# A change to a kernel

A Trainium2 kernel in raw Bass. Each change is traced through the code before it is run; then its result is given, and at the end why.

## The inputs

From the reference program:

~~~python
D_MODEL = 1024
BATCH = 1
SEQ = 512
DEPTH = 2
HEAD_DIM = 64
SWA_HEADS = 8
SWA_KV_HEADS = 2
SWA_WINDOW = 128
SWA_BLOCK = SWA_WINDOW
RWKV_HEADS = 8
RWKV_DIM = RWKV_HEADS * HEAD_DIM
RWKV_W_LORA = 64
RWKV_A_LORA = 64
RWKV_G_LORA = 128
RWKV_GN_EPS = 64e-5
NSA_HEADS = 16
NSA_KV_HEADS = 4
CMP_LEN = 32
CMP_STRIDE = 16
CMP_HIDDEN = 256
SEL_LEN = 64
N_SEL = 8
NSA_WINDOW = 256
NSA_QBLOCK = 64
N_BRANCH = 3
D_FF = 2816
CONV_WIDTH = 3
NORM_EPS = 1e-6
N_EVEN = (DEPTH + 1) // 2
N_ODD = DEPTH // 2
SWA_Q_COLS = SWA_HEADS * HEAD_DIM
SWA_KV_COLS = SWA_KV_HEADS * HEAD_DIM
SWA_COLS = SWA_Q_COLS + 2 * SWA_KV_COLS
RWKV_SPLITS = (RWKV_DIM, RWKV_DIM, RWKV_DIM, RWKV_W_LORA, RWKV_A_LORA, RWKV_G_LORA)
RWKV_COLS = sum(RWKV_SPLITS)
HY_COLS = SWA_COLS + RWKV_COLS
HY_OUT = SWA_Q_COLS + RWKV_DIM
NSA_KV_COLS = NSA_KV_HEADS * HEAD_DIM
NSA_SPLITS = (NSA_HEADS * HEAD_DIM,) + (NSA_KV_COLS,) * 6 + (NSA_HEADS * N_BRANCH,)
NSA_COLS = sum(NSA_SPLITS)
DEPTH_2 = 1
def setup_inputs(seed=0):
    out = dict(first_inputs(seed))
    for name, value in second_inputs(seed + 1).items():
        if name != "x":
            out[name + "_2"] = value
    return out
def setup_inputs(seed=0):
    import zlib
    import numpy as np
    out = dict(_drawn_inputs(seed))
    spreads = {}
    factors = {'swa_sinks': 3.041,
     'rwkv_ln_b': 4.396,
     'nsa_cmp_pos_k': 8.0,
     'ffn_conv_b': 6.283,
     'ffn1_norm_pre_2': 3.357,
     'ffn1_norm_post_2': 4.923,
     'mix_norm_post_2': 2.749,
     'rel_bias_table_2': 3.701,
     'lru_b_x_2': 8.0,
     'lru_b_a_2': 23.339,
     'ffn2_norm_pre_2': 4.065,
     'ffn2_norm_post_2': 6.075}
    for name, (base, spread) in spreads.items():
        noise = np.random.default_rng([zlib.crc32(name.encode()), seed]).standard_normal(out[name].shape)
        drawn = base * np.exp(spread * noise) if base else spread * noise
        out[name] = __import__('jax').numpy.asarray(drawn.astype(out[name].dtype))
    for name, factor in factors.items():
        out[name] = (out[name] * factor).astype(out[name].dtype)
    return out
~~~

## The kernel

This version passes the check below. Parts that the changes do not touch are left out, as marked.

~~~python
from contextlib import ExitStack
import numpy as np
import concourse.bass as bass
from concourse import mybir
F32 = mybir.dt.float32
F32R = mybir.dt.float32r
ALU = mybir.AluOpType
ACT = mybir.ActivationFunctionType
AX = mybir.AxisListType
P = 128
T = 512
D = 1024
KD = D // P
D_FF = 2816
KF = D_FF // P
EPS = 1e-6
UB = 8
SLOTS = 6
# ... lines 19 to 24 stand in the diff
    def __init__(self, k, name, parts, banks=None):
        self.banks, self.bank_wait = [], []
        for t in range(len(parts)):
            bank = banks[t % len(banks)] if banks else (k.tiles + t) % BANKS
            self.banks.append(bank)
            self.bank_wait.append(k.last_tile.get(bank, 0))
            k.last_tile[bank] = k.tiles + t + 1
        self.w = k.w[name]
        self.parts = parts
        self.tiles = len(parts)
        self.u0, self.n0 = k.units, k.tiles
        self.at, self.tile_mm = [], []
        self.ends = set()
        b = 0
        blocks = sum(kt for kt, _, _ in parts)
        for kt, _, _ in parts:
# ... lines 41 to 53 left out
    def unit(self, t, kk):
        return self.u0 + (self.at[t] + kk) // UB
# ... lines 56 to 61 left out
class Kit:
# ... lines 63 to 68 left out
        self.phases = []
# ... lines 70 to 72 left out
    def span(self, name, n):
        base = self.counts.get(name, 0)
        self.counts[name] = base + n
        return base
    def v(self, name, t=0, n=1):
        c = self.cols[name]
        return self.vec[:, c + t:c + t + n]
    def bank(self, g, t):
        return self.psum[:, g.banks[t]]
# ... lines 82 to 93 left out
    def dve_prepare(self, dve, upto):
        while self.dve_unit < min(upto, self.units):
            u = self.dve_unit
            dve.wait_ge(self.hi_done, u + 1)
            dve.tensor_tensor(self.w_lo[u % SLOTS][:], self.raw[u % SLOTS][:], self.w_hi[u % SLOTS][:].bitcast(F32),
                              ALU.subtract).then_inc(self.lo_done, 1)
            self.dve_unit += 1
    def act_ahead(self, act, g, t):
        self.act_prepare(act, g.last_unit(t) + 1 + AHEAD)
    def dve_ahead(self, dve, g, t):
        self.dve_prepare(dve, g.last_unit(t) + 1 + AHEAD)
    def weights(self, g, t, kk):
        u, c = g.unit(t, kk), (g.at[t] + kk) % UB * P
        return self.w_hi[u % SLOTS][:, c:c + P], self.w_lo[u % SLOTS][:, c:c + P]
    def wait_bank(self, pe, g, t):
        if g.bank_wait[t]:
            pe.wait_ge(self.bank_free, g.bank_wait[t])
    def pe_block(self, pe, g, t, kk):
        kt, x_hi, x_lo = g.parts[t]
        bank, (hi, lo) = self.bank(g, t), self.weights(g, t, kk)
        if kk == 0:
            self.wait_bank(pe, g, t)
        if kk == 0 or (g.at[t] + kk) % UB == 0:
            pe.wait_ge(self.lo_done, g.unit(t, kk) + 1)
        pe.matmul(bank[:], hi, x_hi[:, kk], start=kk == 0, stop=False)
        pe.matmul(bank[:], hi, x_lo[:, kk], start=False, stop=False)
        mm = pe.matmul(bank[:], lo, x_hi[:, kk], start=False, stop=kk == kt - 1)
        if g.at[t] + kk in g.ends:
            mm.then_inc(self.mm, 1)
    def pe_tile(self, pe, g, t, wait_k=None):
        for kk in range(g.parts[t][0]):
# ... lines 125 to 154 stand in the diff
        for _ in range(n):
            pe.matmul(bank[:, 0:P], self.ones[:], self.ones[:], start=True, stop=True)
    def tile_ready(self, eng, g, t):
        eng.wait_ge(self.mm, g.tile_mm[t])
    def tile_kept(self, eng, g, t):
        eng.wait_ge(self.bank_free, g.n0 + t + 1)
def no_part(*_):
    pass
class Phase:
    def __init__(self, act=no_part, pool=no_part, pe=no_part, dve=no_part):
        self.act, self.pool, self.pe, self.dve = act, pool, pe, dve
class Boundary:
    def __init__(self, k, gain, sem, first=None):
        self.k, self.gain, self.first = k, gain, first
# ... lines 169 to 201 stand in the diff
        dve.wait_ge(self.squared, self.event * KD + t + 1)
        if t == 1:
            dve.tensor_tensor(k.acc[:], k.sq[0][:], k.sq[1][:], ALU.add).then_inc(k.x_summed, 1)
# ... lines 205 to 299 stand in the diff
        sem(f"up_{n}") for n in ("first", "tap1", "tap2", "opened", "scaled", "high", "low"))
    n0 = k.span("up", KF)
    v0 = k.span("up_conv", KF) if conv else 0
    c, h_hi, h_lo, pre = mem.c, mem.h_hi, mem.h_lo, k.sq
    def act(act):
        for p in range(KF):
            k.act_ahead(act, g, 2 * p)
            k.tile_kept(act, g, 2 * p)
            if conv:
                act.activation(c[p % 2][:], pre[p % 2][:], ACT.Identity, bias=k.v(conv + "_b", p),
                               scale=k.v(conv + "_w2", p)).then_inc(first, 1)
            else:
                act.activation(c[p % 2][:], pre[p % 2][:], ACT.Silu).then_inc(opened, 1)
            k.act_ahead(act, g, 2 * p + 1)
# ... lines 314 to 318 left out
    def dve(dve):
        norm.rn_ready(dve)
        for p in range(KF):
            gate, val = k.bank(g, 2 * p), k.bank(g, 2 * p + 1)
            k.dve_ahead(dve, g, 2 * p)
            k.tile_ready(dve, g, 2 * p)
            dve.tensor_tensor(pre[p % 2][:], gate[:], k.rn[:], ALU.mult).then_inc(k.bank_free, 1)
            if conv:
                dve.wait_ge(first, v0 + p + 1)
                dve.scalar_tensor_tensor(out=c[p % 2][:, 1:T], in0=pre[p % 2][:, 0:T - 1], scalar=k.v(conv + "_w1", p),
                                         in1=c[p % 2][:, 1:T], op0=ALU.mult, op1=ALU.add).then_inc(tap1, 1)
                dve.wait_ge(tap1, v0 + p + 1)
                dve.scalar_tensor_tensor(out=c[p % 2][:, 2:T], in0=pre[p % 2][:, 0:T - 2], scalar=k.v(conv + "_w0", p),
                                         in1=c[p % 2][:, 2:T], op0=ALU.mult, op1=ALU.add).then_inc(tap2, 1)
            k.dve_ahead(dve, g, 2 * p + 1)
            dve.wait_ge(opened, n0 + p + 1)
            dve.tensor_tensor(c[p % 2][:], c[p % 2][:], k.rn[:], ALU.mult).then_inc(scaled, 1)
            k.tile_ready(dve, g, 2 * p + 1)
            dve.wait_ge(scaled, n0 + p + 1)
# ... lines 338 to 344 stand in the diff
    g = Product(k, down, plain(KD, KF, mem.h_hi, mem.h_lo))
    return residual(k, g, mem.m, gain_post, gain_next, sem, h_ready), g
HD = 64
CH = 64
TT = T // P
DECAY = float(np.exp(-0.5))
# ... lines 351 to 353 left out
def hybrid_input(k, name, z, keep_scale, mu, mem, sem, norm, const_ready):
    g = Product(k, name, plain(20, KD, k.x_hi, k.x_lo))
    kept, mixed, low, lora, sig, sqk, ssk, normc, lnn, inv, cum, prev, exps, own, rk, bs, bon, b2 = (
        sem(f"rw_{n}") for n in ("kept", "mixed", "low", "lora", "sig", "sqk", "ssk", "normc", "lnn", "inv",
                                 "cum", "prev", "exps", "own", "rk", "bs", "bon", "b2"))
    zr, zk, zv = (z[:, 6 + 4 * j:10 + 4 * j] for j in range(3))
    square = (k.acc, k.r)
    one, two = k.psum[:, 6], k.psum[:, 7]
    def act(act):
        for i in range(20):
# ... lines 364 to 382 left out
            if 10 <= i < 14:
                t = i - 10
                act.wait_ge(normc, t + 1)
                act.activation(mem.a[:, t], mem.a[:, t], ACT.Ln).then_inc(lnn, 1)
                act.wait_ge(lnn, t + 1)
                act.activation(mem.a[:, t], mem.a[:, t], ACT.Exp, scale=-0.5).then_inc(inv, 1)
            if 10 <= i < 14:
                t = i - 10
                act.wait_ge(cum, t + 1)
                act.activation(mem.e1[:, t], mem.l[:, t], ACT.Exp, scale=-DECAY).then_inc(exps, 1)
                act.wait_ge(prev, t + 1)
                act.activation(mem.ld[:, t], mem.ld[:, t], ACT.Exp, scale=-DECAY).then_inc(exps, 1)
                act.wait_ge(exps, 3 * t + 1)
                act.activation(mem.l[:, t], mem.l[:, t], ACT.Exp, scale=DECAY).then_inc(exps, 1)
            if HY_ORDER[i] >= 6:
# ... lines 398 to 404 stand in the diff
                c = slice(t * P, (t + 1) * P)
                if t == 0:
                    pe.wait_ge(mem.loaded, 32)
                    pe.wait_ge(low, 1)
                else:
                    pe.wait_ge(sig, 2 * t)
# ... lines 411 to 517 left out
        self.at = {s: n for n, s in enumerate(self.steps)}
# ... lines 519 to 525 left out
def rwkv_core(k, z, mem, before, sem):
# ... lines 527 to 529 left out
    low, high = slice(0, HD), slice(HD, P)
# ... lines 531 to 540 left out
    def pe(pe):
# ... lines 542 to 549 left out
        def square(db, lhs, rhs):
            for hh in range(8):
                for c in range(2):
                    mm = pe.matmul(db[halves[c], 0, hh * HD:(hh + 1) * HD], block(lhs, c, hh), block(rhs, c, hh), start=True, stop=True)
            mm.then_inc(made, 1)
# ... lines 555 to 765 left out
class RecurrentOut:
    STEPS = (("mean", 0), ("mean", 1), ("var", 0), ("mean", 2), ("var", 1), ("mean", 3), ("var", 2), ("gate", 0), ("var", 3),
             ("gate", 1), ("gate", 2), ("gate", 3))
    def __init__(self, k, mem, before, bonus_done, sem):
        self.k, self.mem, self.before, self.bonus_done = k, mem, before, bonus_done
        self.mean, self.centred, self.squared, self.var, self.root, self.own, self.gated, self.opened, self.high, self.low = (
            sem(f"gn_{n}") for n in ("mean", "centred", "squared", "var", "root", "own", "gated", "opened", "high", "low"))
        self.bank = k.psum[:, 7]
# ... lines 774 to 861 left out
        self.group, self.scores, self.items, self.blocks, self.last = group, scores, items, blocks, last
# ... lines 863 to 865 left out
def paired_attention(k, mem, groups, parts, before, sem, head, guest=None):
    score, low, prob, turned, copied, mixed, taken, own, back, high, lowered = (
        sem(f"pa_{n}") for n in ("score", "low", "prob", "turned", "copied", "mixed", "taken", "own", "back", "high", "lowered"))
    score_bank = ((k.psum[:, 0], k.psum[:, 1]), (k.psum[:, 2], k.psum[:, 3]))
    turn_bank, out_bank = (k.psum[:, 4], k.psum[:, 5]), (k.psum[:, 6],) if guest else (k.psum[:, 6], k.psum[:, 7])
    N, G = len(parts), len(groups)
# ... lines 872 to 874 left out
    ends = {part.group: p for p, part in enumerate(parts) if part.last}
# ... lines 876 to 880 left out
        for n, (_, _, _, place) in enumerate(part.blocks):
# ... lines 882 to 891 left out
    s0, l0, p0 = k.span("pa_score", N), k.span("pa_low", sum(len(x.items) for x in parts)), k.span("pa_prob", sum(len(x.items) for x in parts) + (2 * G if sinks else 0))
    t0, c0 = k.span("pa_turned", sum(len(c) for c in chunks)), k.span("pa_copied", sum(len(c) for c in chunks))
# ... lines 894 to 975 left out
    def act(act):
# ... lines 977 to 979 left out
        def exps(p):
# ... lines 981 to 990 left out
            if sinks:
                for half in range(2):
                    i = base - l0 + half
                    act.activation(mem.es[:, i:i + 1], groups[parts[p].group].sinks[half], ACT.Exp, scale=-1.0,
                                   bias=mem.mn[:, i:i + 1]).then_inc(prob, 1)
# ... lines 996 to 1076 left out
    k.phases.append(Phase(pe=pe, act=act, dve=dve))
def turn_values(k, pieces, before, sem, spread=None):
    turned, kept = sem("values_turned"), sem("values_kept")
    n0 = k.values_turned
# ... lines 1081 to 1083 left out
        for n, (sources, _) in enumerate(pieces):
# ... lines 1085 to 1113 left out
    k.phases.append(Phase(dve=sinks, pool=clear))
    groups, parts = [], []
# ... lines 1116 to 1136 left out
NG, NH = 4, 16
NC = (T - 32) // 16 + 1
# ... lines 1139 to 1141 left out
SEGS, SEG = NG * T // 16, T // 16
def nsa_input(k, z, mem, dram, sem, norm):
    g = Product(k, "nsa_in", plain(21, KD, k.x_hi, k.x_lo))
    hidden, opened, made, kept, gates_turned, gates_open, valid, cleared = (
# ... lines 1146 to 1151 left out
    def act(act):
        for i in range(21):
# ... lines 1154 to 1163 left out
            if i in (7, 13):
# ... lines 1165 to 1171 left out
                for ft in range(2):
                    act.activation(mem.hid[:, s, ft], seg[:, ft], ACT.Gelu_apprx_tanh,
                                   bias=mem.hb[:, s, ft:ft + 1]).then_inc(opened, 1)
            if i == 9:
                act.wait_ge(made, 1)
                for at in (0, NC + T):
                    act.activation(mem.keys[:, :, at:at + NC], two[:, 0:64].rearrange("p (a n) -> p a n", a=2)[:, :, 0:NC],
                                   ACT.Copy).then_inc(kept, 1)
            if i in (10, 12):
                for t in (i - 10, i - 9):
                    act.wait_ge(made, 2 + t)
                    act.activation(mem.vt[t][:].rearrange("p (s v) -> p s v", v=HD + 1)[:, :, 0:HD],
                                   turns[t].rearrange("p (s v) -> p s v", v=HD), ACT.Copy).then_inc(kept, 1)
            if i == 14:
                act.wait_ge(gates_turned, 1)
                act.activation(mem.gates[:], two.rearrange("p (t n) -> p t n", t=TT)[:, :, 0:3 * NH], ACT.Sigmoid).then_inc(gates_open, 1)
            if i == 16:
                act.wait_ge(made, 6)
                act.wait_ge(cleared, 3)
                for half in range(2):
                    r = slice(half * 32, half * 32 + NC)
# ... lines 1193 to 1199 stand in the diff
                if s == 0:
                    pe.wait_ge(loaded_k, 16 * 5)
                    pe.wait_ge(cleared, 5)
                else:
                    pe.wait_ge(loaded_v, 16)
                    pe.wait_ge(kept, 6)
# ... lines 1206 to 1242 left out
    def dve(dve):
        norm.rn_ready(dve)
        for i in range(21):
            k.dve_ahead(dve, g, i)
            if i == 15:
                dve.wait_ge(gates_open, 1)
                g0 = mem.gates[:, 0].rearrange("p (h b) -> p h b", b=3)[:, :, 0]
                dve.tensor_scalar(g0, g0, k.first_block[:, 0:1], None, ALU.mult).then_inc(valid, 1)
            k.tile_ready(dve, g, i)
            f = NSA_ORDER[i]
            out, product, factor = mem.keys[:, f - ZKW, NC:NC + T] if f in (ZKW, ZKW + 1) else z[:, f], k.bank(g, i)[:], k.rn[:]
            if ZKC <= f < ZKC + 4:
                out = out.rearrange("p (b n) -> p n b", b=16)
                product, factor = (x.rearrange("p (n b) -> p n b", b=16) for x in (product, factor))
            dve.scalar_tensor_tensor(out=out, in0=product, scalar=k.v("scale1", f), in1=factor,
                                     op0=ALU.mult, op1=ALU.mult).then_inc(k.bank_free, 1)
    def pool(pool):
# ... lines 1260 to 1262 left out
        for half in range(2):
# ... lines 1264 to 1273 left out
        for s in range(2):
            pool.wait_ge(moved[s], 64)
            last = mem.wide[s][:].rearrange("p (c b n) -> p c b n", c=NG, b=16)[:, NG - 1, :, SEG - 1]
# ... lines 1277 to 1282 left out
    k.phases.append(Phase(act=act, pe=pe, dve=dve, pool=pool))
# ... lines 1284 to 1296 left out
def nsa(k, z, mem, ready, sem, head):
    V, least = HD + 1, 3.0e38
    groups, parts = [], []
    for pair in range(2):
        for j in range(4):
            for t in range(TT):
                w0 = max(t - 2, 0)
                nw, ns = (t - w0 + 1) * P, (t + 1) * P
                first, at_comp, at_local = (0, 0, NC) if t < TT - 1 else (NC + w0 * P, nw, 0)
# ... lines 1306 to 1334 left out
def lru_input(k, name, mem, sem, norm):
    g = Product(k, name, plain(KD, KD, k.x_hi, k.x_lo), range(BANKS))
    first, tap1, tap2, tap3, sp = (sem(f"lru_{n}") for n in ("first", "tap1", "tap2", "tap3", "sp"))
    c = mem.lru_small
    def act(act):
# ... lines 1340 to 1344 left out
        for t in range(KD):
            k.act_ahead(act, g, t)
            k.tile_kept(act, g, t)
            act.activation(mem.xc[:, t], k.sq[t % 2][:], ACT.Identity, bias=k.v("lconv_b", t),
                           scale=k.v("lconv_w3", t)).then_inc(first, 1)
    def dve(dve):
        norm.rn_ready(dve)
        for t in range(KD):
            k.dve_ahead(dve, g, t)
            k.tile_ready(dve, g, t)
            dve.tensor_tensor(k.sq[t % 2][:], k.bank(g, t)[:], k.rn[:], ALU.mult).then_inc(k.bank_free, 1)
            for d, (before, after) in enumerate(((first, tap1), (tap1, tap2), (tap2, tap3)), 1):
                dve.wait_ge(before, t + 1)
                dve.scalar_tensor_tensor(out=mem.xc[:, t, d:T], in0=k.sq[t % 2][:, 0:T - d], scalar=k.v(f"lconv_w{3 - d}", t),
                                         in1=mem.xc[:, t, d:T], op0=ALU.mult, op1=ALU.add).then_inc(after, 1)
        dve.wait_ge(sp, 3)
        dve.tensor_scalar(c[:, 1], k.v("a_param", 0, KD), -1.0, 0.0, ALU.mult, ALU.max).then_inc(sp, 1)
        dve.wait_ge(sp, 4)
        dve.tensor_tensor(c[:, 1], c[:, 1], c[:, 0], ALU.add).then_inc(sp, 1)
# ... lines 1364 to 1370 stand in the diff
        self.k, self.mem, self.source, self.dram = k, mem, source, dram
        self.tap3, self.sp = sem("lru_tap3"), sem("lru_sp")
        self.pair, self.gx, self.ga, self.ex, self.th, self.own, self.q, self.root, self.b, self.h = (
            sem(f"lru_{n}") for n in ("pair", "gx", "ga", "ex", "th", "own", "q", "root", "b", "h"))
        self.picked, self.made, self.written = sem("rel_picked"), sem("rel_made"), sem("rel_written")
        self.ones = sem("dl_ones")
# ... lines 1377 to 1411 left out
    def act(self, act, h):
# ... lines 1413 to 1423 left out
        if h in (9, 16):
# ... lines 1425 to 1427 left out
            first = 0 if h == 9 else 4
# ... lines 1429 to 1433 left out
    def dve(self, dve, h):
        if h == 1:
            mem, half = self.mem, SKEW // 2
            dve.wait_ge(self.picked, 1)
            for j, bank in enumerate((3, 7)):
                dve.tensor_tensor(mem.rv[:, j * half:(j + 1) * half], mem.rmask[:, j * half:(j + 1) * half],
                                  self.k.psum[0:12, bank, 0:half], ALU.subtract).then_inc(self.made, 1)
        if 11 <= h < 15:
            self.squares(dve, h - 11)
# ... lines 1443 to 1481 left out
class Dilated:
    VALUES = {0: 0, 1: 1, 2: 2}
    SCORES = {0: 0, 3: 1, 5: 2, 7: 3}
    TURNS = {3: (0, 0), 5: (1, 0), 6: (1, 1), 8: (2, 0), 9: (2, 1), 10: (3, 0), 11: (3, 1), 12: (3, 2)}
# ... lines 1486 to 1507 left out
    def pe(self, pe, h):
        k, mem, s, z = self.k, self.mem, self.s, self.z
        if h - 1 in self.TURNS:
            t, c = self.TURNS[h - 1]
            n, blocks, first, last = self.chunks[(t, c)]
# ... lines 1513 to 1539 left out
        if h in self.TURNS:
            t, c = self.TURNS[h]
            n, blocks, _, _ = self.chunks[(t, c)]
# ... lines 1543 to 1630 left out
        for half in range(2):
# ... lines 1632 to 1643 left out
    def dve(dve):
        for i in range(g.tiles):
            k.dve_ahead(dve, g, i)
            pieces.dve(dve, 2 * i)
            pieces.dve(dve, 2 * i + 1)
            if s == 1:
                scan.tail_dve(dve, i)
            k.tile_ready(dve, g, i)
            dve.scalar_tensor_tensor(out=mem.z[s % 2][:, i], in0=k.bank(g, i)[:], scalar=k.v("scale2", i), in1=k.rn[:],
                                     op0=ALU.mult, op1=ALU.mult).then_inc(k.bank_free, 1)
    k.phases.append(Phase(act=act, pe=lambda pe: hosted_pe(k, pe, g, pieces), dve=dve, pool=scan.pool if s == 0 else no_part))
# ... lines 1655 to 1657 left out
    opened, product, high, low = (sem(f"rec_{n}") for n in ("opened", "product", "high", "low"))
# ... lines 1659 to 1667 left out
    def dve(dve):
        scan.done(dve)
        for t in range(KD):
            k.dve_ahead(dve, g, t)
            pieces.dve(dve, 2 * t)
            pieces.dve(dve, 2 * t + 1)
            k.tile_ready(dve, g, t)
            dve.tensor_tensor(mem.c[t % 2][:], k.bank(g, t)[:], k.rn[:], ALU.mult).then_inc(k.bank_free, 1)
            dve.wait_ge(opened, t + 1)
            dve.tensor_tensor(k.ht[t % 2][:], mem.c[t % 2][:], mem.h[:, t], ALU.mult).then_inc(product, 1)
            dve.wait_ge(high, t + 1)
            dve.tensor_tensor(mem.rec_lo[:, t], k.ht[t % 2][:], mem.rec_hi[:, t].bitcast(F32), ALU.subtract).then_inc(low, 1)
    k.phases.append(Phase(act=act, pe=lambda pe: hosted_pe(k, pe, g, pieces), dve=dve))
    return lambda eng: eng.wait_ge(low, KD)
def blend(k, mem, attended, recurred, sem):
    at, rec, h = (4, mem.at_hi, mem.at_lo), (KD, mem.rec_hi, mem.rec_lo), (KD, k.x_hi, k.x_lo)
    g = Product(k, "blend", [at, h, rec, h] * KD)
    opened, summed, high, low = (sem(f"bl_{n}") for n in ("opened", "summed", "high", "low"))
# ... lines 1686 to 1701 left out
    def dve(dve):
        for f in range(KD):
            for b in range(2):
                gate = 4 * f + 2 * b + 1
                k.dve_ahead(dve, g, gate)
                k.tile_ready(dve, g, gate)
                dve.tensor_tensor(mem.c[b][:], k.bank(g, gate)[:], k.rn[:], ALU.mult).then_inc(gated, 1)
                dve.wait_ge(opened, 2 * f + b + 1)
                dve.tensor_tensor(k.ht[b][:], mem.c[b][:], k.bank(g, gate - 1)[:], ALU.mult).then_inc(k.bank_free, 2)
            k.tile_kept(dve, g, 4 * f + 3)
            if f:
                dve.wait_ge(low, f)
            dve.tensor_tensor(k.r[:], k.ht[0][:], k.ht[1][:], ALU.add).then_inc(summed, 1)
            dve.wait_ge(high, f + 1)
            dve.tensor_tensor(mem.m_lo[:, f], k.r[:], mem.m_hi[:, f].bitcast(F32), ALU.subtract).then_inc(low, 1)
    k.phases.append(Phase(act=act, pe=pe, dve=dve))
# ... lines 1718 to 1757 left out
def build(nc, dram, cols, ccols, out):
    names = {}
    with ExitStack() as ctx:
        def sem(name):
            if name not in names:
                names[name] = ctx.enter_context(nc.semaphore(name))
            return names[name]
        def sb(name, shape, dt=F32, stack=ctx):
            return stack.enter_context(nc.sbuf_tensor(name, shape, dt))
# ... lines 1767 to 1780 left out
        k.sq = [sb(f"sq{j}", [P, T]) for j in range(2)]
        k.ht = [sb(f"ht{j}", [P, T]) for j in range(2)]
        k.acc, k.ln, k.r, k.rn = (sb(n, [P, T]) for n in ("acc", "ln", "r", "rn"))
        k.ones, k.mean, k.gn_eps, k.keep_scale = sb("ones", [P, P]), sb("mean", [P, P]), sb("gn_eps", [P, 1]), sb("keep_scale", [P, 20])
        k.eps = sb("eps", [P, 1])
# ... lines 1786 to 1790 left out
        k.stat_bank, k.warm_bank = psum[:, 6], psum[:, 7]
        k.raw_in = [sem(f"raw_in{j}") for j in range(SLOTS)]
        k.hi_done, k.lo_done, k.mm, k.bank_free = sem("hi_done"), sem("lo_done"), sem("mm"), sem("bank_free")
        k.x_updated, k.x_hi_done, k.x_lo_done, k.x_summed, k.x_stat = (
            sem(n) for n in ("x_updated", "x_hi_done", "x_lo_done", "x_summed", "x_stat"))
        loaded, loaded_const, set_up, stored = sem("loaded"), sem("loaded_const"), sem("set_up"), sem("stored")
# ... lines 1797 to 1799 left out
        N = Memory()
# ... lines 1801 to 1805 left out
        k.x_hi = sb("x_hi", [P, KD, T], F32R)
        k.x_lo = sb("x_lo", [P, KD, T], F32R)
# ... lines 1808 to 1835 left out
        with ExitStack() as s:
# ... lines 1837 to 1849 left out
            with ExitStack() as s2:
                last = [sb(f"dil_last{j}", [P, T], stack=s2) for j in range(7)]
# ... lines 1852 to 1885 left out
        def wait_x(eng, t):
            if t == 0:
                eng.wait_ge(loaded, 16)
            eng.wait_ge(x_in[t // 2], 32)
        norm = first_norm(k, "mix_pre0", sem, wait_x)
# ... lines 1891 to 1898 left out
        k.phases.append(Phase(act=load_late))
# ... lines 1900 to 1905 left out
        k.phases.append(Phase(pool=clear))
# ... lines 1907 to 1916 left out
        head = EarlyHead(k, g, (4, 5, 6, 7, 0, 1, 2, 3), hybrid_ready)
        swa(k, z0, S, core.done, sem, head, rout)
        norm = residual(k, g, mix_m, "mix_post0", "ffn_pre0", sem, head=head)
        norm, ffn0 = feed_forward(k, "up0", "down0", ffn, norm, "ffn_post0", "mix_pre1", sem, "conv0")
        nsa_in, load_nsa, nsa_ready = nsa_input(k, z1, N, dram, sem, norm)
        g = Product(k, "nsa_out", plain(KD, KD, k.x_hi, k.x_lo), range(BANKS))
        head = EarlyHead(k, g, range(KD), lambda pe, kk: pe.wait_ge(heads_done, 4 + kk + 1))
        nsa(k, z1, N, nsa_ready, sem, head)
        norm = residual(k, g, mix_m, "mix_post1", "ffn_pre1", sem, head=head)
        norm, _ = feed_forward(k, "up1", "down1", ffn, norm, "ffn_post1", "f1_pre", sem, "conv1")
        norm, ffn_end = feed_forward(k, "f1up", "f1down", ffn, norm, "f1_post", "mix_pre2", sem)
# ... lines 1928 to 1935 left out
        k.phases.append(Phase(act=load_lru))
# ... lines 1937 to 1945 left out
        norm = residual(k, g, ffn.m, "mix_post2", "f2_pre", sem, merged_done)
        last, _ = feed_forward(k, "f2up", "f2down", ffn, norm, "f2_post", None, sem)
        block = ctx.enter_context(nc.Block())
        @block.sync
        def _(sp):
            sp.dma_start(vec[:], dram["in_vec"]).then_inc(loaded, 16)
            k.sp_units(sp, 0, SLOTS)
            sp.dma_start(const[:], dram["in_const"]).then_inc(loaded_const, 16)
            sp.dma_start(L0.wa2[:], dram["in_wa2"]).then_inc(L0.loaded, 16)
            sp.dma_start(L0.keep[:], dram["c_keep"]).then_inc(L0.loaded, 16)
            k.sp_units(sp, SLOTS, nsa_in.u0 + SLOTS)
# ... lines 1957 to 1966 stand in the diff
                act.dma_start(k.x[:, t], dram["in_x"][:, t]).then_inc(x_in[t // 2], 16)
# ... lines 1968 to 1977 stand in the diff
                ph.pool(pool)
        @block.tensor
        def _(pe):
            pe.wait_ge(set_up, 4)
            for ph in k.phases:
                ph.pe(pe)
        @block.vector
        def _(dve):
            dve.memset(k.ones[:], 1.0).then_inc(set_up, 1)
            dve.memset(k.mean[:], 1.0 / D).then_inc(set_up, 1)
            dve.memset(k.eps[:], EPS).then_inc(set_up, 1)
# ... lines 1989 to 1999 left out
def kernel(**inputs):
# ... lines 2001 to 2003 left out
    def blocks(w):
        K, N = w.shape
# ... lines 2006 to 2008 left out
    def tiles(w):
        return in_units(blocks(w).reshape(-1, P, P))
    def interleave(u, v):
        K, N = u.shape
# ... lines 2013 to 2053 left out
    half = np.arange(P)[:, None] // HD
# ... lines 2055 to 2070 left out
        c, at = {}, 0
# ... lines 2072 to 2098 left out
~~~

## The check

Each version is built for the chip and then run in the instruction-level simulator with its race detector on. The run must end, and the outputs must be finite and agree with the reference within bounds. A version can fail by a data race, a semaphore race, a deadlock, NaN or inf, wrong values, a read of memory that it has not written, or a refusal by the build. The simulator fills memory that was never written with NaN and refuses most reads of bytes that still belong to an earlier tile.

## Change 1, to the kernel above

~~~diff
--- before.py
+++ after.py
@@ -19,6 +19,8 @@
 AHEAD = 4
 BANKS = 6
 HEADS_OUT = 4
+HALVED = 2
+ALL, TOKENS = slice(0, T), (slice(0, T // 2), slice(T // 2, T))
 LN_EXP = "natural_log_exp_and_others"
 BIG = 1.0e30
 class Product:
@@ -125,30 +127,54 @@
             if wait_k:
                 wait_k(pe, kk)
             self.pe_block(pe, g, t, kk)
-    def pe_head(self, pe, g, event):
+    def pe_half_block(self, pe, g, t, kk, bank, half):
+        kt, x_hi, x_lo = g.parts[t]
+        (hi, lo), c = self.weights(g, t, kk), TOKENS[half]
+        if half == 0:
+            if kk == 0:
+                self.wait_bank(pe, g, t)
+            if kk == 0 or (g.at[t] + kk) % UB == 0:
+                pe.wait_ge(self.lo_done, g.unit(t, kk) + 1)
+        pe.matmul(bank[:, c], hi, x_hi[:, kk, c], start=kk == 0, stop=False)
+        pe.matmul(bank[:, c], hi, x_lo[:, kk, c], start=False, stop=False)
+        mm = pe.matmul(bank[:, c], lo, x_hi[:, kk, c], start=False, stop=kk == kt - 1)
+        if half == 1 and g.at[t] + kk in g.ends:
+            mm.then_inc(self.mm, 1)
+        return mm
+    def pe_head(self, pe, g, norm):
         kt, x_hi, x_lo = g.parts[0]
-        for kk in range(kt + 1):
-            if kk < kt:
-                pe.wait_ge(self.x_hi_done, event * KD + kk + 1)
-                for t in range(HEADS_OUT):
-                    hi, lo = self.weights(g, t, kk)
-                    if kk == 0:
-                        self.wait_bank(pe, g, t)
-                        pe.wait_ge(self.lo_done, g.unit(t, 0) + 1)
-                    pe.matmul(self.bank(g, t)[:], hi, x_hi[:, kk], start=kk == 0, stop=False)
-                    pe.matmul(self.bank(g, t)[:], lo, x_hi[:, kk], start=False, stop=False)
-            if kk == kt:
-                pe.wait_ge(self.x_summed, (event + 1) * (KD - 1))
-                pe.matmul(self.stat_bank[:], self.mean[:], self.acc[:], start=True, stop=True).then_inc(self.x_stat, 1)
-            if kk >= 1:
-                pe.wait_ge(self.x_lo_done, event * KD + kk)
-                for t in range(HEADS_OUT):
-                    hi, _ = self.weights(g, t, kk - 1)
-                    mm = pe.matmul(self.bank(g, t)[:], hi, x_lo[:, kk - 1], start=False, stop=kk == kt)
-                    if kk == kt:
-                        mm.then_inc(self.mm, 1)
-    def pe_normed(self, pe, g, event):
-        self.pe_head(pe, g, event)
+        last = len(norm.pieces) - 1
+        def high(n):
+            kk, c = norm.pieces[n]
+            pe.wait_ge(self.x_hi_done, norm.hi0 + n + 1)
+            for t in range(HEADS_OUT):
+                hi, lo = self.weights(g, t, kk)
+                if n == 0:
+                    self.wait_bank(pe, g, t)
+                    pe.wait_ge(self.lo_done, g.unit(t, 0) + 1)
+                    if t == HEADS_OUT // 2:
+                        norm.last_stat(pe)
+                pe.matmul(self.bank(g, t)[:, c], hi, x_hi[:, kk, c], start=n == 0, stop=False)
+                pe.matmul(self.bank(g, t)[:, c], lo, x_hi[:, kk, c], start=False, stop=False)
+        def low(n):
+            kk, c = norm.pieces[n]
+            pe.wait_ge(self.x_lo_done, norm.lo0 + n + 1)
+            for t in range(HEADS_OUT):
+                hi, _ = self.weights(g, t, kk)
+                mm = pe.matmul(self.bank(g, t)[:, c], hi, x_lo[:, kk, c], start=False, stop=n == last)
+                if n == last:
+                    mm.then_inc(self.mm, 1)
+        for n in range(last + 1):
+            if norm.halved and n == norm.halved:
+                low(n - 1)
+            high(n)
+            if n >= 1 and n != norm.halved:
+                low(n - 1)
+        pe.wait_ge(self.x_summed, (norm.event + 1) * (KD - 1))
+        pe.matmul(self.stat_bank[:], self.mean[:], self.acc[:], start=True, stop=True).then_inc(self.x_stat, 1)
+        low(last)
+    def pe_normed(self, pe, g, norm):
+        self.pe_head(pe, g, norm)
         for t in range(HEADS_OUT, g.tiles):
             self.pe_tile(pe, g, t)
     def warm(self, pe, bank, n):
@@ -169,33 +195,51 @@
         self.event = k.span("boundaries", 1)
         self.term, self.squared, self.root = sem("x_term"), sem("x_squared"), sem("x_root")
         self.next_unit = k.units
-        self.held = k.ht if gain else k.ht + k.sq
-        self.updates = 0 if first else k.span("x_updates", KD)
-        self.terms = 0 if first else k.span("x_terms", KD)
-    def wait_x(self, eng, t):
+        self.halved = 0 if first else HALVED if gain else KD
+        self.pieces = [(t, half) for half in TOKENS for t in range(self.halved)] + [(t, ALL) for t in range(self.halved, KD)]
+        self.held = k.ht if gain else k.ht + k.sq[:1]
+        n = len(self.pieces)
+        self.hi0, self.lo0 = k.span("x_hi", n if gain else 0), k.span("x_lo", n if gain else 0)
+        self.updates = 0 if first else k.span("x_updates", n)
+        self.terms = 0 if first else k.span("x_terms", n)
+    def wait_x(self, eng, n):
         if self.first:
-            self.first(eng, t)
+            self.first(eng, n)
         else:
-            eng.wait_ge(self.k.x_updated, self.updates + t + 1)
+            eng.wait_ge(self.k.x_updated, self.updates + n + 1)
+    def high(self, act, n):
+        k, (t, c) = self.k, self.pieces[n]
+        self.wait_x(act, n)
+        act.activation(k.x_hi[:, t, c], k.x[:, t, c], ACT.Copy, scale=k.v(self.gain, t)).then_inc(k.x_hi_done, 1)
+    def square(self, act, t):
+        k = self.k
+        if t >= 2:
+            act.wait_ge(k.x_summed, self.event * (KD - 1) + max(1, t - 2))
+        act.activation(k.sq[t % 2][:], k.x[:, t], ACT.Square).then_inc(self.squared, 1)
     def act(self, act):
-        k, n0 = self.k, self.event * KD
+        k, late = self.k, self.halved
+        for n in range(late, 2 * late):
+            self.high(act, n)
         for t in range(KD):
-            self.wait_x(act, t)
-            act.activation(k.x_hi[:, t], k.x[:, t], ACT.Copy, scale=k.v(self.gain, t)).then_inc(k.x_hi_done, 1)
+            if t >= late:
+                self.high(act, t + late)
             if t == 0 and self.first:
                 k.act_prepare(act, HEADS_OUT)
-            if t >= 2:
-                act.wait_ge(k.x_summed, self.event * (KD - 1) + max(1, t - 2))
-            act.activation(k.sq[t % 2][:], k.x[:, t], ACT.Square).then_inc(self.squared, 1)
+            if not late:
+                self.square(act, t)
+            elif t >= 1:
+                self.square(act, t - 1)
+        if late:
+            self.square(act, KD - 1)
         k.act_prepare(act, self.next_unit + SLOTS)
         act.wait_ge(k.x_stat, self.event + 1)
         act.activation(k.ln[:], k.stat_bank[:], ACT.Ln, bias=k.eps[:, 0:1]).then_inc(self.root, 1)
         act.wait_ge(self.root, 2 * self.event + 1)
         act.activation(k.rn[:], k.ln[:], ACT.Exp, scale=-0.5).then_inc(self.root, 1)
-    def low(self, dve, t):
-        k = self.k
-        dve.wait_ge(k.x_hi_done, self.event * KD + t + 1)
-        dve.scalar_tensor_tensor(out=k.x_lo[:, t], in0=k.x[:, t], scalar=k.v(self.gain, t), in1=k.x_hi[:, t].bitcast(F32),
+    def low(self, dve, n):
+        k, (t, c) = self.k, self.pieces[n]
+        dve.wait_ge(k.x_hi_done, self.hi0 + n + 1)
+        dve.scalar_tensor_tensor(out=k.x_lo[:, t, c], in0=k.x[:, t, c], scalar=k.v(self.gain, t), in1=k.x_hi[:, t, c].bitcast(F32),
                                  op0=ALU.mult, op1=ALU.subtract).then_inc(k.x_lo_done, 1)
     def add_square(self, dve, t):
         k, s0 = self.k, self.event * (KD - 1)
@@ -205,95 +249,156 @@
         elif t > 1:
             dve.wait_ge(k.x_summed, s0 + t - 1)
             dve.tensor_tensor(k.acc[:], k.acc[:], k.sq[t % 2][:], ALU.add).then_inc(k.x_summed, 1)
-    def update(self, dve, m, t):
-        k = self.k
-        if t >= 4:
-            dve.wait_ge(k.x_updated, self.updates + t - 3)
-        dve.tensor_tensor(self.held[t % len(self.held)][:], m[:, t], k.r[:], ALU.mult).then_inc(self.term, 1)
-    def add(self, dve, t):
-        k = self.k
-        dve.wait_ge(self.term, self.terms + t + 1)
-        dve.tensor_tensor(k.x[:, t], k.x[:, t], self.held[t % len(self.held)][:], ALU.add).then_inc(k.x_updated, 1)
-    def dve(self, dve, m=None):
-        if m is not None:
-            self.update(dve, m, 0)
+    def update(self, dve, m, n):
+        k, (t, c), deep = self.k, self.pieces[n], len(self.held)
+        if n >= deep:
+            dve.wait_ge(k.x_updated, self.updates + n - deep + 1)
+        dve.tensor_tensor(self.held[n % deep][:, c], m[:, t, c], k.r[:, c], ALU.mult).then_inc(self.term, 1)
+    def add(self, dve, n):
+        k, (t, c) = self.k, self.pieces[n]
+        dve.wait_ge(self.term, self.terms + n + 1)
+        dve.tensor_tensor(k.x[:, t, c], k.x[:, t, c], self.held[n % len(self.held)][:, c], ALU.add).then_inc(k.x_updated, 1)
+    def dve(self, dve):
         for t in range(KD):
-            if m is None:
-                self.first(dve, t)
-            else:
-                self.add(dve, t)
-                if t + 1 < KD:
-                    self.update(dve, m, t + 1)
+            self.first(dve, t)
             if t >= 1:
                 self.low(dve, t - 1)
                 self.add_square(dve, t - 1)
-            if t == 0 and self.first:
+            if t == 0:
                 self.k.dve_prepare(dve, HEADS_OUT)
         self.low(dve, KD - 1)
         self.add_square(dve, KD - 1)
         self.k.dve_prepare(dve, self.next_unit + SLOTS)
+    def dve_halved(self, dve, m, second_half, roots):
+        late, n = self.halved, len(self.pieces)
+        roots(dve, 0)
+        for j in range(late):
+            self.update(dve, m, j)
+            self.add(dve, j)
+        for j in range(late - 1):
+            self.low(dve, j)
+        second_half(dve)
+        self.low(dve, late - 1)
+        roots(dve, 1)
+        self.update(dve, m, late)
+        for j in range(late, n):
+            self.add(dve, j)
+            if j + 1 < n:
+                self.update(dve, m, j + 1)
+            if j > late:
+                self.low(dve, j - 1)
+            if j - late > late:
+                self.add_square(dve, j - late - 2)
+        self.low(dve, n - 1)
+        self.add_square(dve, KD - 2)
+        self.add_square(dve, KD - 1)
+        self.k.dve_prepare(dve, self.next_unit + SLOTS)
+    def dve_last(self, dve, m, second_half, roots):
+        roots(dve, 0)
+        for n in range(2 * KD):
+            if n == 1:
+                second_half(dve)
+            if n == KD:
+                roots(dve, 1)
+            self.update(dve, m, n)
+            self.add(dve, n)
     def rn_ready(self, eng):
         eng.wait_ge(self.root, 2 * self.event + 2)
 def first_norm(k, gain, sem, wait_x):
     b = Boundary(k, gain, sem, wait_x)
+    b.last_stat = no_part
     k.phases.append(Phase(act=b.act, dve=b.dve))
     return b
 def residual(k, g, m, gain_post, gain_pre, sem, wait_input=None, head=None):
-    squared, summed, stat, root, kept = (sem(f"post_{n}") for n in ("squared", "summed", "stat", "root", "kept"))
+    squared, summed, stat, root, half_done = (sem(f"post_{n}") for n in ("squared", "summed", "stat", "root", "half_done"))
     e = k.span("post_events", 1)
-    n0, s0 = e * KD, e * (KD - 2)
-    b = Boundary(k, gain_pre, sem) if gain_pre else None
-    last = Boundary(k, None, sem) if not gain_pre else None
+    n0, s0, c0, r0 = e * (KD + 1), e * (KD - 2), 2 * e, 4 * e
+    b = Boundary(k, gain_pre, sem)
+    t, kt = KD - 1, g.parts[KD - 1][0]
+    banks = (k.bank(g, t), k.warm_bank)
     def act(act):
-        for t in range(KD):
-            k.act_ahead(act, g, t)
-            if t == KD - 1:
-                act.preload_act_table_set(LN_EXP)
-            k.tile_ready(act, g, t)
-            if t >= 2:
-                act.wait_ge(summed, s0 + max(1, t - 2))
-            act.activation(k.sq[t % 2][:], k.bank(g, t)[:], ACT.Square).then_inc(squared, 1)
-        act.wait_ge(stat, e + 1)
-        act.activation(k.ln[:], k.stat_bank[:], ACT.Ln, bias=k.eps[:, 0:1]).then_inc(root, 1)
-        act.wait_ge(root, 2 * e + 1)
-        act.activation(k.r[:], k.ln[:], ACT.Exp, scale=-0.5).then_inc(root, 1)
-        if b:
+        for i in range(KD - 1):
+            k.act_ahead(act, g, i)
+            k.tile_ready(act, g, i)
+            if i >= 2:
+                act.wait_ge(summed, s0 + max(1, i - 2))
+            act.activation(k.sq[i % 2][:], k.bank(g, i)[:], ACT.Square).then_inc(squared, 1)
+        k.act_ahead(act, g, t)
+        act.preload_act_table_set(LN_EXP)
+        def half_root(half):
+            c = TOKENS[half]
+            act.wait_ge(stat, c0 + half + 1)
+            act.activation(k.ln[:, c], k.stat_bank[:, c], ACT.Ln, bias=k.eps[:, 0:1]).then_inc(root, 1)
+            act.wait_ge(root, r0 + 2 * half + 1)
+            act.activation(k.r[:, c], k.ln[:, c], ACT.Exp, scale=-0.5).then_inc(root, 1)
+        act.wait_ge(summed, s0 + t - 2)
+        act.wait_ge(half_done, e + 1)
+        act.activation(k.sq[t % 2][:, TOKENS[0]], banks[0][:, TOKENS[0]], ACT.Square).then_inc(squared, 1)
+        half_root(0)
+        if gain_pre:
+            b.high(act, 0)
+        k.tile_ready(act, g, t)
+        act.activation(k.sq[t % 2][:, TOKENS[1]], banks[1][:, TOKENS[1]], ACT.Square).then_inc(squared, 1)
+        if gain_pre:
+            for n in range(1, HALVED):
+                b.high(act, n)
+        half_root(1)
+        if gain_pre:
             b.act(act)
+    def first_stat(pe):
+        pe.wait_ge(squared, n0 + KD)
+        pe.matmul(k.stat_bank[:, TOKENS[0]], k.mean[:], k.sq[t % 2][:, TOKENS[0]], start=False, stop=True).then_inc(stat, 1)
+    def last_stat(pe):
+        pe.wait_ge(squared, n0 + KD + 1)
+        pe.matmul(k.stat_bank[:, TOKENS[1]], k.mean[:], k.sq[t % 2][:, TOKENS[1]], start=False, stop=True).then_inc(stat, 1)
     def pe(pe):
-        for t in range(HEADS_OUT if head else 0, KD - 1):
-            k.pe_tile(pe, g, t, wait_input if t == 0 else None)
-        t, kt = KD - 1, g.parts[KD - 1][0]
-        for kk in range(kt - 1):
-            k.pe_block(pe, g, t, kk)
-        pe.wait_ge(summed, s0 + KD - 2)
-        pe.matmul(k.stat_bank[:], k.mean[:], k.acc[:], start=True, stop=False)
-        k.pe_block(pe, g, t, kt - 1)
-        k.warm(pe, k.warm_bank, 3)
-        pe.wait_ge(squared, n0 + KD)
-        pe.matmul(k.stat_bank[:], k.mean[:], k.sq[t % 2][:], start=False, stop=True).then_inc(stat, 1)
-        k.warm(pe, k.warm_bank, 16)
+        for i in range(HEADS_OUT if head else 0, KD - 1):
+            k.pe_tile(pe, g, i, wait_input if i == 0 else None)
+        at = g.at[t]
+        firsts = [0] + [kk for kk in range(1, kt) if (at + kk) % UB == 0]
+        for first, end in zip(firsts, firsts[1:] + [kt]):
+            for half in range(2):
+                for kk in range(first, end):
+                    if kk == kt - 1 and half == 0:
+                        pe.wait_ge(summed, s0 + KD - 2)
+                        pe.matmul(k.stat_bank[:, TOKENS[0]], k.mean[:], k.acc[:, TOKENS[0]], start=True, stop=False)
+                    if kk == kt - 5 and half == 1:
+                        first_stat(pe)
+                    if kk == kt - 1 and half == 1:
+                        pe.wait_ge(root, r0 + 1)
+                        pe.matmul(k.stat_bank[:, TOKENS[1]], k.mean[:], k.acc[:, TOKENS[1]], start=True, stop=False)
+                    mm = k.pe_half_block(pe, g, t, kk, banks[half], half)
+                    if half == 0 and kk == kt - 1:
+                        mm.then_inc(half_done, 1)
+        if not gain_pre:
+            last_stat(pe)
     def dve(dve):
-        for t in range(KD):
-            k.dve_ahead(dve, g, t)
-            dve.wait_ge(squared, n0 + t + 1)
-            if t == 1:
+        for i in range(KD - 1):
+            k.dve_ahead(dve, g, i)
+            dve.wait_ge(squared, n0 + i + 1)
+            if i == 1:
                 dve.tensor_tensor(k.acc[:], k.sq[0][:], k.sq[1][:], ALU.add).then_inc(summed, 1)
-            elif 1 < t < KD - 1:
-                dve.wait_ge(summed, s0 + t - 1)
-                dve.tensor_tensor(k.acc[:], k.acc[:], k.sq[t % 2][:], ALU.add).then_inc(summed, 1)
-            dve.tensor_scalar(m[:, t], k.bank(g, t)[:], k.v(gain_post, t), None, ALU.mult).then_inc(k.bank_free, 1)
-        dve.wait_ge(k.bank_free, g.n0 + g.tiles)
-        dve.wait_ge(root, 2 * e + 2)
-        if b:
-            b.dve(dve, m)
+            elif i > 1:
+                dve.wait_ge(summed, s0 + i - 1)
+                dve.tensor_tensor(k.acc[:], k.acc[:], k.sq[i % 2][:], ALU.add).then_inc(summed, 1)
+            dve.tensor_scalar(m[:, i], k.bank(g, i)[:], k.v(gain_post, i), None, ALU.mult).then_inc(k.bank_free, 1)
+        k.dve_ahead(dve, g, t)
+        dve.wait_ge(squared, n0 + KD)
+        dve.tensor_scalar(m[:, t, TOKENS[0]], banks[0][:, TOKENS[0]], k.v(gain_post, t), None, ALU.mult)
+        dve.wait_ge(k.bank_free, g.n0 + t)
+        def second_half(dve):
+            dve.wait_ge(squared, n0 + KD + 1)
+            dve.tensor_scalar(m[:, t, TOKENS[1]], banks[1][:, TOKENS[1]], k.v(gain_post, t), None, ALU.mult).then_inc(k.bank_free, 1)
+            dve.wait_ge(k.bank_free, g.n0 + g.tiles)
+        def roots(dve, half):
+            dve.wait_ge(root, r0 + 2 * half + 2)
+        if gain_pre:
+            b.dve_halved(dve, m, second_half, roots)
         else:
-            last.update(dve, m, 0)
-            for t in range(KD):
-                if t + 1 < KD:
-                    last.update(dve, m, t + 1)
-                last.add(dve, t)
+            b.dve_last(dve, m, second_half, roots)
+    b.last_stat = last_stat
     k.phases.append(Phase(act=act, pe=pe, dve=dve))
-    return b or last
+    return b
 def ffn_up(k, name, mem, sem, norm, conv=None):
     g = Product(k, name, plain(2 * KF, KD, k.x_hi, k.x_lo))
     first, tap1, tap2, opened, scaled, high, low = (
@@ -338,7 +443,7 @@
             dve.tensor_tensor(k.ht[p % 2][:], c[p % 2][:], val[:], ALU.mult).then_inc(k.bank_free, 1)
             dve.wait_ge(high, n0 + p + 1)
             dve.tensor_tensor(h_lo[:, p], k.ht[p % 2][:], h_hi[:, p].bitcast(F32), ALU.subtract).then_inc(low, 1)
-    k.phases.append(Phase(act=act, pe=lambda pe: k.pe_normed(pe, g, norm.event), dve=dve))
+    k.phases.append(Phase(act=act, pe=lambda pe: k.pe_normed(pe, g, norm), dve=dve))
     return lambda pe, t: pe.wait_ge(low, n0 + t + 1)
 def feed_forward(k, up, down, mem, norm, gain_post, gain_next, sem, conv=None):
     h_ready = ffn_up(k, up, mem, sem, norm, conv)
@@ -398,7 +503,7 @@
                 k.tile_kept(act, g, i)
                 act.activation(z[:, HY_ORDER[i]], k.sq[i % 2][:], ACT.Identity, scale=keep_scale(HY_ORDER[i])).then_inc(kept, 1)
     def pe(pe):
-        k.pe_head(pe, g, norm.event)
+        k.pe_head(pe, g, norm)
         for i in range(HEADS_OUT, 20):
             if 5 <= i < 9:
                 t = i - 5
@@ -1193,7 +1298,7 @@
                     act.activation(mem.vc[r].rearrange("p (a h v) -> p a h v", a=2, h=2)[:, :, half, 0:HD],
                                    two[r, 0:2 * HD].rearrange("p (a v) -> p a v", a=2), ACT.Copy).then_inc(kept, 1)
     def pe(pe):
-        k.pe_head(pe, g, norm.event)
+        k.pe_head(pe, g, norm)
         for i in range(HEADS_OUT, 21):
             if i in (7, 13):
                 s = (i - 7) // 6
@@ -1364,7 +1469,7 @@
         dve.wait_ge(sp, 5)
         dve.tensor_scalar(c[:, 2], c[:, 1], -8.0, None, ALU.mult).then_inc(sp, 1)
         dve.tensor_scalar(c[:, 3], c[:, 1], -4.0, None, ALU.mult).then_inc(sp, 1)
-    k.phases.append(Phase(act=act, pe=lambda pe: k.pe_normed(pe, g, norm.event), dve=dve))
+    k.phases.append(Phase(act=act, pe=lambda pe: k.pe_normed(pe, g, norm), dve=dve))
     return g
 class Scan:
     def __init__(self, k, mem, source, dram, sem):
@@ -1957,10 +2062,11 @@
             ffn0.finished(sp, k)
             load_nsa(sp)
             k.sp_units(sp, nsa_in.u0 + SLOTS, k.units)
-            for t in range(0, KD, 2):
-                last.wait_x(sp, t)
-                sp.dma_start(out[:, t], k.x[:, t]).then_inc(stored, 16)
-            sp.wait_ge(stored, 16 * KD)
+            for n in range(0, 2 * KD, 2):
+                t, c = last.pieces[n]
+                last.wait_x(sp, n)
+                sp.dma_start(out[:, t, c], k.x[:, t, c]).then_inc(stored, 16)
+            sp.wait_ge(stored, 32 * KD)
         @block.scalar
         def _(act):
             for t in range(KD):
@@ -1968,10 +2074,11 @@
             act.wait_ge(set_up, 4)
             for ph in k.phases:
                 ph.act(act)
-            for t in range(1, KD, 2):
-                last.wait_x(act, t)
-                act.dma_start(out[:, t], k.x[:, t]).then_inc(stored, 16)
-            act.wait_ge(stored, 16 * KD)
+            for n in range(1, 2 * KD, 2):
+                t, c = last.pieces[n]
+                last.wait_x(act, n)
+                act.dma_start(out[:, t, c], k.x[:, t, c]).then_inc(stored, 16)
+            act.wait_ge(stored, 32 * KD)
         @block.gpsimd
         def _(pool):
             for ph in k.phases:
~~~

### Trace

1. The diff, hunk by hunk.
- Constants: `HALVED = 2`, `ALL`, `TOKENS` (0:256, 256:512).
- `Kit`: new `pe_half_block`; `pe_head` walks `norm.pieces` and calls `norm.last_stat`. Banks of g tiles 0–3, `stat_bank` (6), sems `x_hi_done`, `x_lo_done`, `mm`, `x_stat`.
- `Boundary`: pieces, spans `x_hi`, `x_lo`, `x_updates`, `x_terms`; `held` is `k.ht` or `k.ht + k.sq[:1]`; new `high`, `square`, `dve_halved`, `dve_last`.
- `residual`: last tile in two halves, half 0 in `k.bank(g, t)`, half 1 in `warm_bank` (7); `kept` becomes `half_done`; per-event bases 9, 6, 2, 4. The `warm` calls go.
- Callers pass `norm` rather than `norm.event`.
- Output DMAs: 16 half pieces, `32 * KD`.

2. Pieces. With a gain: (0,T0),(1,T0),(0,T1),(1,T1),(2,ALL)…(7,ALL), 10 pieces. First norm: 8 whole pieces. Last: 16. ACT issues `high` 0, then 1, then 2 and 3 (`range(late, 2 * late)`), then `t + late` = 4…9: ten increments in piece order, matching the span. DVE lows go 0, 1, then 2…8 in the loop and 9 after it: ten, in order. `hi0` and `lo0` count correctly after a first event of 8.

3. Does an accumulation group in `pe_head` break with halves in one bank? Only n=0 has `start=n == 0`, on columns 0:256. The Trainium skill's PSUM page states that the first-matmul flag clears the written-bits of the whole 2 KiB bank and not its data, so piece 2's first write to 256:512 with start=False overwrites, and `lo` then adds. Pieces 4–9 add to both. Low order is 0, then 1 before high(2), then 2…9. Each kk and token range gets hi·hi, lo·hi and hi·lo once. `mm` rises once per t at n=9, four in all as before.

4. `stat_bank`. Half 0: start=True with `acc[:, T0]` at half 0, kk=kt-1; then `first_stat` at half 1, kk=kt-5; then half 1 start=True at kk=kt-1. For kt=8, at=56: one segment 0–8, kk=3 then 7. For kt=22, at=154: boundaries kk=6 and 14, last segment 14–22 holds 17 and 21. So half 0's group is closed before the second start clears the bits; its data stays. Could ACT be reading bank 6 when PE writes there? `pe.wait_ge(root, r0 + 1)` follows the half 0 Ln, the only PSUM read; Exp reads `k.ln`. `last_stat` adds to half 1 with its bits set, no start on bank 6 intervening. The later x_stat start waits x_summed, which follows `roots(dve, 1)`, hence after the second Ln.

5. Counts in `residual`. squared: 7 whole plus 2 halves = 9 = KD+1. summed: i=1..6, 6. stat 2. root 4: half 1 waits r0+3 for its Ln and r0+4 for its Exp. half_done is incremented once, by half 0's last matmul; `mm` only by half 1, so no matmul carries both.

6. Weight slots. Could ACT reuse a slot between the halves? `mm` for a unit end rises only when `half == 1 and ... in g.ends`, and segments are cut where `(at + kk) % UB == 0`, so both halves of a unit run before its increment. The lo_done wait at half 0 covers half 1, which follows on the queue.

7. Does PE half 1 still read `x_hi` while `high(0)` overwrites it? For products whose input is x_hi (nsa_out), half 1 reads `x_hi[:, kk, 256:512]`; high(0), low(0) touch columns 0:256 and follow `half_done`, raised after every half 0 block of the single segment (at=56). Pieces 2 and up follow root r0+4, hence PE's `last_stat`, after all of half 1.

8. Deadlock, run by hand. PE ends half 0; ACT squares, `first_stat`, Ln, Exp. DVE roots(0): update 0, add 0, update 1, add 1; ACT high(0); DVE low(0), then second_half waits squared 9. ACT `tile_ready` needs PE half 1, which needs only root r0+1. It runs; ACT squares half 1, high(1). PE enters `pe_head`: high(0) has hi0+1; wait_bank may need bank_free of g's last tile, which second_half raises without `last_stat`. At t=2 `last_stat` runs, ACT half_root(1), DVE roots(1). That closes.

9. Middle of the boundary. DVE j=5: add(5), update(6), low(4), add_square(1). ACT at t=3: high(5) needs add(5); square(2) waits x_summed 1, which add_square(1) gives, needing square(1) from t=2. At j=9: low(8), add_square(5); square(5) follows high(8) and waits 3. Skipping add_square(0) loses no sum, since t=1 adds sq[0] and sq[1]; seven increments remain. square(0) follows piece 3, so x tile 0 is whole.

10. `held`. update(n) waits updates+n-deep+1, exactly add(n-deep). For `last`, depth 3 uses sq[0]; its last reader, the i=6 add, is ordered through summed, PE and root. sq[1] is excluded.

11. An instruction without an increment: `dve.tensor_scalar(m[:, t, TOKENS[0]], ...)`. Its bytes are read at piece 9 (or 7 of the last), and its PSUM bank is rewritten later. Does anything order it? second_half's tensor_scalar, later on the same queue, raises bank_free, and DVE waits `g.n0 + g.tiles`. The skill calls the Vector queue strict FIFO with the next operation held until the pipe empties at the drain, and warns that the drain alone does not make data visible; here a semaphore on the later operation plus many operations stand between. The ordering rests on in-order completion, so some risk stays.

12. Bank 7. Half 1 writes it earlier than `warm` did, by less than one tile. Earlier readers in attention and lru lead to the product's own inputs, where PE waits; parts of that lie in lines left out. Afterwards ACT and DVE reads are serial (`squared, n0 + KD + 1`), and low(1) follows second_half, so later PE users are behind x_lo_done.

13. Tail. Even n on SP, odd on ACT: 16 DMAs × 16 = 256 = 32·8. `last_stat` is issued for the no-gain case. dve_last: second_half at n=1, m[:,7] first read at n=7, roots(1) at n=8.

14. Weighing. No printed line yields a certain fault. The riskiest accesses are the increment-free half write of m, closed by `dve.wait_ge(k.bank_free, g.n0 + g.tiles)`, and the shared-bank starts, closed by `start=n == 0`. The forecast is a pass, with a data race as the likeliest alternative.

Verdict before the run: it passes the check (chance of passing: 76 in 100).

### Result

The version passed the check. It also gave the right result on a Trainium2 chip.

## Why change 1 passed

A near version deadlocked:

~~~text
DeadlockException: Deadlock detected!
simulate(): machine quiescent with 55 timeline(s) still parked — deadlock:
  core 0 I-119: parked on SemWait { wait: SyncWait { sync_type: semaphore, id: 108, ant_name: Some("mm"), wait_mode: sem_ge_imm, wait_value: Some(29), wait_reg: None }, receive_overhead_ns: 0 }
  core 0 I-1493: parked on SemWait { wait: SyncWait { sync_type: semaphore, id: 113, ant_name: Some("x_summed"), wait_mode: sem_ge_imm, wait_value: Some(8), wait_reg: None }, receive_overhead_ns: 8 }
[cut]
~~~

From that version to this one:

~~~diff
--- before.py
+++ after.py
@@ -289,5 +289,5 @@
                 self.low(dve, j - 1)
             if j - late > late:
-                self.add_square(dve, j - late - 1)
+                self.add_square(dve, j - late - 2)
         self.low(dve, n - 1)
         self.add_square(dve, KD - 2)
~~~

The fragile place is the order of square sums in `dve_halved`, where ACT and DVE wait on each other. The loop calls `self.add_square(dve, j - late - 2)` for j = 5 to 9, giving t = 1 to 5; the two calls after it give 6 and 7. The t = 1 call is the one that starts `k.acc` and raises `x_summed` first; ACT's `square(2)` waits for that first increment. By j = 5 the squares 0 and 1 depend only on updates DVE has already issued.

The near version used `j - late - 1`, so its loop ran t = 2 to 6 and never called t = 1. In event 1, the first halved boundary, `square(2)` waits for `x_summed` ≥ 1·7 + 1 = 8, the value on which I-1493 is parked. DVE stops in `add_square(2)` on `squared` ≥ 11, which needs that same `square(2)`. I-1493 is likely ACT's wait, since the message names no engine. The parked `mm` ≥ 29 wait is not pinned to one line here. The rule, that a wait whose increment is behind it in a cycle never ends, comes from the code and the message.

The trace in hindsight. The forecast was right. Step 9 decided it: it ran j = 5 to `add_square(1)`, matched it with `square(2)`, and counted seven sums, the exact place where the near version broke.

Step 8 is false in "which needs only root r0+1": half 1 also holds `first_stat`, which waits `squared` ≥ n0 + KD. The conclusion stands, because ACT's half 0 square precedes it.

The simulator pass and the correct chip run give no sign of trouble from step 11's increment-free write of `m` in the runs made; they do not prove that ordering. Step 12 rested partly on left-out lines for earlier users of bank 7.

To carry over. When a change delays one engine's accumulation loop behind another's, list the indices the shifted calls really take, and check that the first one, which raises the semaphore the other engine awaits, is called and early enough.
